# A change to a kernel

A Trainium2 kernel in Tile for eight cores. Each change is traced through the code before it is run; then its result is given, and at the end why.

## The inputs

From the reference program:

~~~python
D_MODEL = 1024
BATCH = 1
SEQ = 256
DEPTH = 1
MIX_WIDTH = D_MODEL
HEAD_DIM = 64
ATTN_WIDTH = MIX_WIDTH // 2
N_ATTN_HEADS = ATTN_WIDTH // HEAD_DIM
CONV_WIDTH = MIX_WIDTH - ATTN_WIDTH
CONV_GROUPS = 8
CONV_KERNEL = 31
MOBA_BLOCK = 256
MOBA_TOPK = 3
Q_CHUNK = 32
N_BUCKETS = 32
MAX_DISTANCE = 1024
FFN_HIDDEN = 2816
FFN_CONV = 3
EPS = 1e-6
NEG = -1e30
kernel_name = "hymba_moba_conformer_convffn_adaln"
_drawn_inputs = setup_float32
def setup_float32(seed: int = 0) -> dict:
    key = jax.random.key(0)
    ks = jax.random.split(key, 20)
    D, F = D_MODEL, FFN_HIDDEN
    n_in = 3 * ATTN_WIDTH + 2 * CONV_WIDTH
    nrm = jax.random.normal
    f32 = jnp.float32
    return {
        "x": nrm(ks[0], (BATCH, SEQ, D), f32),
        "c": nrm(ks[1], (BATCH, D), f32),
        "rel_bias": 0.5 * nrm(ks[2], (N_ATTN_HEADS, N_BUCKETS), f32),
        "ada_w": 0.5 * D ** -0.5 * nrm(ks[3], (DEPTH, D, 6 * D), f32),
        "ada_b": 0.02 * nrm(ks[4], (DEPTH, 6 * D), f32),
        "norm1_g": 1.0 + 0.05 * nrm(ks[5], (DEPTH, D), f32),
        "w_in": D ** -0.5 * nrm(ks[6], (DEPTH, D, n_in), f32),
        "q_norm_g": 1.0 + 0.05 * nrm(ks[7], (DEPTH, HEAD_DIM), f32),
        "k_norm_g": 1.0 + 0.05 * nrm(ks[8], (DEPTH, HEAD_DIM), f32),
        "conv_dw_w": CONV_KERNEL ** -0.5 * nrm(ks[9], (DEPTH, CONV_KERNEL, CONV_WIDTH), f32),
        "conv_dw_b": 0.02 * nrm(ks[10], (DEPTH, CONV_WIDTH), f32),
        "conv_norm_g": 1.0 + 0.05 * nrm(ks[11], (DEPTH, CONV_WIDTH), f32),
        "conv_norm_b": 0.02 * nrm(ks[12], (DEPTH, CONV_WIDTH), f32),
        "w_out": MIX_WIDTH ** -0.5 * nrm(ks[13], (DEPTH, MIX_WIDTH, D), f32),
        "norm2_g": 1.0 + 0.05 * nrm(ks[14], (DEPTH, D), f32),
        "w_up": D ** -0.5 * nrm(ks[15], (DEPTH, D, 2 * F), f32),
        "ffn_dw_w": FFN_CONV ** -0.5 * nrm(ks[16], (DEPTH, FFN_CONV, 2 * F), f32),
        "ffn_dw_b": 0.02 * nrm(ks[17], (DEPTH, 2 * F), f32),
        "w_down": F ** -0.5 * nrm(ks[18], (DEPTH, F, D), f32),
    }
def setup_float32(seed=0):
    import zlib
    import numpy as np
    out = dict(_drawn_inputs(seed))
    spreads = {}
    factors = {'rel_bias': 2.933,
     'ada_b': 2.775,
     'norm1_g': 6.585,
     'q_norm_g': 8.0,
     'k_norm_g': 8.0,
     'conv_dw_b': 8.0,
     'conv_norm_g': 7.189,
     'conv_norm_b': 29.733,
     'norm2_g': 3.757,
     'ffn_dw_b': 8.0}
    for name, (base, spread) in spreads.items():
        noise = np.random.default_rng([zlib.crc32(name.encode()), seed]).standard_normal(out[name].shape)
        drawn = base * np.exp(spread * noise) if base else spread * noise
        out[name] = __import__('jax').numpy.asarray(drawn.astype(out[name].dtype))
    for name, factor in factors.items():
        out[name] = (out[name] * factor).astype(out[name].dtype)
    return out
def setup_inputs():
    return {k: jnp.asarray(v).astype(jnp.bfloat16) for k, v in setup_float32(0).items()}
~~~

## The kernel

This version passes the check below.

~~~python
import numpy as np
import concourse.bass as bass
from concourse import mybir
AF = mybir.ActivationFunctionType
ALU = mybir.AluOpType
AX = mybir.AxisListType
BF = mybir.dt.bfloat16
FH = mybir.dt.float16
F32 = mybir.dt.float32
ALL8 = ("core_a", "core_b", "hbm")
BUCKET_STARTS = [0, 1, 2, 3, 4, 5, 6, 7, 8, 9, 10, 11, 12, 13, 14, 15, 16, 21, 27, 35, 46, 59, 77, 99, 128, 166, 216]
EPS = 1e-6
def input_shard_spec():
    return {
        "c": (None, ALL8),
        "rel_bias": (ALL8, None),
        "ada_w": (None, ALL8, None),
        "conv_dw_w": (None, None, ALL8),
        "conv_dw_b": (None, ALL8),
        "conv_norm_g": (None, ALL8),
        "conv_norm_b": (None, ALL8),
        "w_out": (None, None, ALL8),
        "w_down": (None, ALL8, None),
    }
def _onehot():
    import ml_dtypes
    oh = np.zeros((33, 384), np.float32)
    starts = np.array(BUCKET_STARTS)
    for j in range(384):
        d = j - 127
        oh[int(np.searchsorted(starts, d, side="right")) - 1 if d >= 0 else 32, j] = 1.0
    return oh.astype(ml_dtypes.bfloat16)
def _eye():
    import ml_dtypes
    return np.eye(128, dtype=np.float32).astype(ml_dtypes.bfloat16)
def kernel(tc, ins, outs):
    nc = tc.nc
    out = outs[0]
    V, S, G, T, SP = nc.vector, nc.scalar, nc.gpsimd, nc.tensor, nc.sync
    pid = SP.partition_id()
    oh_dram = nc.inline_tensor(_onehot(), name="t5_onehot")
    rank_dram = nc.inline_tensor(np.repeat(np.eye(8, dtype=np.float32)[:, None, :], 128, axis=1), name="rank_onehot")
    eye_dram = nc.inline_tensor(_eye(), name="eye128")
    ET = mybir.EngineType
    with tc.sbuf_pool(name="sb", bufs=1) as sb, tc.psum_pool(name="ps", bufs=1) as pp, tc.tile_pool(name="dr", bufs=1, space=bass.MemoryType.DRAM) as dr:
        with tc.manual_schedule(engines={ET.PE, ET.Activation, ET.DVE, ET.Pool, ET.SP}):
            body(tc, ins, out, V, S, G, T, SP, pid, sb, pp, dr, oh_dram, rank_dram, eye_dram)
def body(tc, ins, out, V, S, G, T, SP, pid, sb, pp, dr, oh_dram, rank_dram, eye_dram):
    def st(shape, dt, name):
        return sb.tile(shape, dt, name=name)
    def mm(name):
        return pp.tile([128, 512], F32, name=name, tag="mm", bufs=6)
    def sm(name):
        return pp.tile([128, 512], F32, name=name, tag="sm", bufs=2)
    def after(inst, *earlier):
        for e in earlier:
            tc.add_manual_dep(inst.ins, e.ins.name, mybir.DependencyInfo(mybir.DependencyClass.Sync, mybir.DependencyReason.DATA), reason="order")
        return inst
    c_t = st([128, 1], BF, "c_t")
    ada = st([128, 6144], BF, "ada")
    x_t = st([128, 2, 1024], BF, "x_t")
    eyeb = st([128, 128], BF, "eyeb")
    win = st([128, 8, 5, 64], BF, "win")
    stg1 = st([56, 128], BF, "stg1")
    stgA = st([16, 128], BF, "stgA")
    stgB = st([13, 128], BF, "stgB")
    stg3 = st([4, 704], BF, "stg3")
    oh = st([33, 384], BF, "oh")
    relc = st([33, 1], BF, "relc")
    rk = st([128, 8], F32, "rk")
    xo = st([128, 2, 128], BF, "xo")
    wout = st([128, 8, 128], BF, "wout")
    wup = st([128, 8, 2, 352], BF, "wup")
    wdn = st([128, 3, 1024], BF, "wdn")
    m1s = st([128, 16], F32, "m1s")
    m1r = st([128, 8, 16], F32, "m1r")
    m2s = st([128, 32], F32, "m2s")
    m2r = st([128, 8, 32], F32, "m2r")
    ys = st([128, 256], BF, "ys")
    yr = st([128, 8, 256], BF, "yr")
    zs = st([128, 256], BF, "zs")
    zr = st([128, 8, 256], BF, "zr")
    qs = st([128, 2], F32, "qs")
    qr = st([128, 8, 2], F32, "qr")
    CH = ((0, 96), (96, 96), (192, 64))
    PT = ((0, 192), (192, 64))
    hs = [st([128, 8, n], BF, f"hs{i}") for i, (_, n) in enumerate(CH)]
    hr = [st([128, 8, n], BF, f"hr{i}") for i, (_, n) in enumerate(CH)]
    fs = [st([n, 128], BF, f"fs{i}") for i, (_, n) in enumerate(CH)]
    fr = [st([n, 8, 128], BF, f"fr{i}") for i, (_, n) in enumerate(CH)]
    onef = st([128, 256], FH, "onef")
    V.memset(onef[:], 1.0)
    V.memset(relc[32:33, :], -1e30)
    V.memset(stgA[0:1, 0:64], 0.0)
    V.memset(stgB[:], 0.0)
    SP.dma_start(out=ada[:, 0:1024], in_=ins["ada_w"][0, :, 0:1024])
    S.dma_start(out=c_t[:], in_=ins["c"][0].rearrange("(p o) -> p o", o=1))
    S.preload_act_table_set("natural_log_exp_and_others")
    SP.dma_start(out=ada[:, 1024:2048], in_=ins["ada_w"][0, :, 1024:2048])
    S.dma_start(out=x_t[:, 0, :], in_=ins["x"][0, 0:128, :])
    SP.dma_start(out=x_t[:, 1, :], in_=ins["x"][0, 128:256, :])
    wi = ins["w_in"][0].rearrange("(k p) (j n) -> p k j n", p=128, j=5)[:, :, :, bass.ds(pid * 64, 64)]
    S.dma_start(out=eyeb[:], in_=eye_dram[:])
    S.dma_start(out=stg1[0:48, :], in_=ins["ada_b"][0].rearrange("(r f) -> r f", f=128))
    SP.dma_start(out=win[:, :, 2, :], in_=wi[:, :, 1, :])
    G.dma_start(out=stg1[48:56, :], in_=ins["norm1_g"][0].rearrange("(r f) -> r f", f=128))
    G.dma_start(out=oh[:], in_=oh_dram[:])
    G.dma_start(out=relc[0:32, :], in_=ins["rel_bias"][0].rearrange("(p o) -> p o", o=1))
    G.dma_start(out=stgA[0:1, 64:128], in_=ins["conv_dw_w"][0, 0:1, :])
    G.dma_start(out=stgA[1:16, :].rearrange("s (two c) -> s two c", two=2), in_=ins["conv_dw_w"][0, 1:31, :].rearrange("(s two) c -> s two c", two=2))
    fpar = st([128, 6, 4], F32, "fpar")
    mhalf = st([128, 2], F32, "mhalf")
    G.memset(fpar[:], 0.0)
    G.memset(mhalf[:], -0.5)
    o64 = st([128, 64], BF, "o64")
    bd = st([128, 128], BF, "bd")
    oneb = st([128, 128], BF, "oneb")
    ok1 = st([128, 1], BF, "ok1")
    epst = st([128, 1], F32, "epst")
    lnb = st([128, 1], F32, "lnb")
    lsc = st([128, 1], F32, "lsc")
    ainp = st([128, 288], FH, "ainp")
    V.memset(epst[:], EPS)
    V.memset(oneb[:], 1.0)
    V.memset(o64[:], 1.0 / 64)
    V.memset(ok1[:], 1.0 / 1024)
    V.memset(ainp[:, 0:32], 0.0)
    V.memset(bd[:], 0.0)
    V.memset(bd[0:64, 0:64], 1.0 / 64)
    V.memset(lnb[0:64, :], EPS)
    V.memset(lnb[64:128, :], 1.0)
    V.memset(lsc[0:64, :], -0.5)
    V.memset(lsc[64:128, :], -1.0)
    def warm(n, w=256):
        p = mm("warm")
        for _ in range(n):
            T.matmul(p[:, 0:w], lhsT=onef[:, 0:128], rhs=onef[:, 0:w], start=True, stop=True)
    with tc.collective(
        replica_groups=[list(range(8))],
        shared_outs=[m1r[:], m2r[:], yr[:], zr[:], qr[:], *[t[:] for t in hr], *[t[:] for t in fr]],
        sems=14,
    ) as cc:
        sems = cc.sems
        def send(dst, src, i):
            n = cc.remote_dma_broadcast_einops(dst, src, remote_sem=sems[i], repeat="R p f -> S p R f")
            cc.wait_inc(sems[i], n, acquire=[dst])
        ce = st([128, 1], F32, "ce")
        cs = st([128, 1], FH, "cs")
        S.activation(ce[:], c_t[:], AF.Exp, scale=-1.0)
        V.tensor_scalar(out=ce[:], in0=ce[:], scalar1=1.0, scalar2=None, op0=ALU.add)
        V.reciprocal(ce[:], ce[:])
        V.tensor_tensor(out=cs[:], in0=c_t[:], in1=ce[:], op=ALU.mult)
        warm(14)
        psm = sm("psm")
        for i in range(16):
            T.matmul(psm[:, i:i + 1], lhsT=ada[:, i * 128:(i + 1) * 128], rhs=cs[:], start=True, stop=True)
        warm(6)
        m1 = V.tensor_copy(m1s[:], psm[:, 0:16])
        send(m1r[:], m1s[:], 0)
        after(SP.dma_start(out=win[:, :, 3, :], in_=wi[:, :, 4, :]), m1)
        SP.dma_start(out=win[:, :, 0, :], in_=wi[:, :, 0, :])
        SP.dma_start(out=win[:, :, 1, :], in_=wi[:, :, 3, :])
        SP.dma_start(out=win[:, :, 4, :], in_=wi[:, :, 2, :])
        G.dma_start(out=stgB[0:1, 0:64], in_=ins["q_norm_g"][:])
        G.dma_start(out=stgB[1:2, 0:64], in_=ins["k_norm_g"][:])
        G.dma_start(out=stgB[2:3, 64:128], in_=ins["conv_dw_b"][:])
        G.dma_start(out=stgB[3:4, 64:128], in_=ins["conv_norm_g"][:])
        G.dma_start(out=stgB[4:5, 64:128], in_=ins["conv_norm_b"][:])
        ps4 = sm("ps4")
        T.matmul(ps4[:, 0:384], lhsT=relc[:, 0:1].broadcast_to([33, 128]), rhs=oh[:], start=True, stop=True)
        par = st([128, 56], F32, "par")
        hpA = st([128, 16], BF, "hpA")
        cen = st([128, 64], FH, "cen")
        ps1 = sm("ps1")
        T.matmul(ps1[:, 64:80], lhsT=stgA[:], rhs=eyeb[0:16, 0:16], start=True, stop=True)
        T.matmul(ps1[:, 0:56], lhsT=stg1[:], rhs=eyeb[0:56, 0:56], start=True, stop=True)
        warm(10)
        sq = st([128, 2, 512], BF, "sq")
        sv = st([128, 2, 512], BF, "sv")
        ss = st([128, 2, 2], F32, "ss")
        rx = st([128, 2], F32, "rx")
        dgx = st([128, 2, 128], FH, "dgx")
        for a in range(2):
            S.activation(sq[:, a, :], x_t[:, a, 0:512], AF.Square, accum_out=ss[:, 0, a:a + 1])
            V.scalar_tensor_tensor(out=sv[:, a, :], in0=x_t[:, a, 512:1024], scalar=1.0, in1=x_t[:, a, 512:1024], op0=ALU.mult, op1=ALU.mult, accum_out=ss[:, 1, a:a + 1])
        tb = st([128, 384], BF, "tb")
        S.activation(tb[:], ps4[:, 0:384], AF.Copy)
        tdr = dr.tile([128 * 384], BF, name="tdr")
        SP.dma_start(out=tdr[:].rearrange("(p f) -> p f", f=384), in_=tb[:])
        V.tensor_tensor(out=rx[:], in0=ss[:, 0, :], in1=ss[:, 1, :], op=ALU.add)
        V.tensor_copy(par[:], ps1[:, 0:56])
        S.activation(rx[:], rx[:], AF.Ln, scale=1.0 / 1024, bias=epst[:])
        S.activation(rx[:], rx[:], AF.Exp, scale=-0.5)
        mod = st([128, 48], F32, "mod")
        s1 = st([128, 8], F32, "s1")
        V.tensor_reduce(out=mod[:, 0:16], in_=m1r[:].rearrange("p r c -> p c r"), op=ALU.add, axis=AX.X)
        for a in range(2):
            V.tensor_scalar(out=dgx[:, a, :], in0=eyeb[:], scalar1=rx[:, a:a + 1], scalar2=None, op0=ALU.mult)
        V.tensor_tensor(out=mod[:, 0:16], in0=mod[:, 0:16], in1=par[:, 0:16], op=ALU.add)
        V.scalar_tensor_tensor(out=s1[:], in0=mod[:, 8:16], scalar=1.0, in1=par[:, 48:56], op0=ALU.add, op1=ALU.mult)
        V.tensor_copy(hpA[:], ps1[:, 64:80])
        for h in range(2):
            V.tensor_scalar(out=cen[h * 64:(h + 1) * 64, :], in0=eyeb[h * 64:(h + 1) * 64, h * 64:(h + 1) * 64], scalar1=-1.0 / 64, scalar2=None, op0=ALU.add)
        V.tensor_copy(bd[64:128, 64:128], eyeb[64:128, 64:128])
        cw = st([128, 16, 64], FH, "cw")
        G.tensor_tensor(out=cw[:], in0=cen[:].rearrange("p (o b) -> p o b", o=1).broadcast_to([128, 16, 64]), in1=hpA[:].rearrange("p (a o) -> p a o", o=1).broadcast_to([128, 16, 64]), op=ALU.mult)
        pst = [mm(f"pst{g}") for g in range(4)]
        for k in range(8):
            for a in range(2):
                T.matmul(pst[k // 2][:, (k % 2) * 256 + a * 128:(k % 2) * 256 + (a + 1) * 128], lhsT=x_t[:, a, k * 128:(k + 1) * 128], rhs=dgx[:, a, :], start=True, stop=True)
        xn = st([128, 8, 256], FH, "xn")
        for k in range(8):
            src = pst[k // 2][:, (k % 2) * 256:(k % 2 + 1) * 256]
            if k // 2 % 2 == 0:
                V.tensor_scalar(out=xn[:, k, :], in0=src, scalar1=s1[:, k:k + 1], scalar2=mod[:, k:k + 1], op0=ALU.mult, op1=ALU.add)
            else:
                S.activation(xn[:, k, :], src, AF.Identity, scale=s1[:, k:k + 1], bias=mod[:, k:k + 1])
        SP.dma_start(out=ada[:, 2048:4096], in_=ins["ada_w"][0, :, 2048:4096])
        SP.dma_start(out=stgB[5:13, :], in_=ins["norm2_g"][0].rearrange("(r f) -> r f", f=128))
        wo = ins["w_out"][0]
        SP.dma_start(out=wout[0:64, :, :], in_=wo[0:512, :].rearrange("(r p) n -> p r n", p=64))
        SP.dma_start(out=stg3[0:3, :].rearrange("k (j n) -> k j n", j=2), in_=ins["ffn_dw_w"][0].rearrange("k (j n) -> k j n", j=2)[:, :, bass.ds(pid * 352, 352)])
        SP.dma_start(out=stg3[3:4, :].rearrange("k (j n) -> k j n", j=2), in_=ins["ffn_dw_b"][:].rearrange("k (j n) -> k j n", j=2)[:, :, bass.ds(pid * 352, 352)])
        biasT = st([128, 256], BF, "biasT")
        SP.dma_start(out=biasT[:], in_=tdr[127:127 + 128 * 383].rearrange("(p f) -> p f", f=383)[:, 0:256])
        SP.dma_start(out=ada[:, 4096:6144], in_=ins["ada_w"][0, :, 4096:6144])
        SP.dma_start(out=wout[64:128, :, :], in_=wo[512:1024, :].rearrange("(r p) n -> p r n", p=64))
        SP.dma_start(out=rk[:], in_=rank_dram[bass.ds(pid, 1), :, :].rearrange("o p f -> p (o f)"))
        SP.dma_start(out=xo[:], in_=ins["x"][0].rearrange("(a p) d -> p a d", p=128)[:, :, bass.ds(pid * 128, 128)])
        wu = ins["w_up"][0].rearrange("(k p) (j n) -> p k j n", p=128, j=2)[:, :, :, bass.ds(pid * 352, 352)]
        SP.dma_start(out=wup[:, :, 1, :], in_=wu[:, :, 1, :])
        SP.dma_start(out=wup[:, :, 0, :], in_=wu[:, :, 0, :])
        psK, psQ = mm("psK"), mm("psQ")
        def proj(ps, lo, ks):
            for k in ks:
                T.matmul(ps[:, 0:256], lhsT=win[:, k, lo:lo + 2, :].rearrange("p a b -> p (a b)"), rhs=xn[:, k, :], start=(k == 0), stop=(k == 7))
        ke = st([128, 256], BF, "ke")
        rke = st([128, 256], F32, "rke")
        sqq = st([64, 256], BF, "sqq")
        rq = st([64, 256], F32, "rq")
        qk = st([64, 2, 256], FH, "qk")
        e1 = st([128, 256], F32, "e1")
        for k in range(0, 8, 2):
            proj(psK, 2, range(k, k + 2))
            warm(1, 128)
        S.activation(e1[64:128, :], psK[64:128, 0:256], AF.Exp, scale=-1.0)
        S.activation(ke[0:64, :], psK[0:64, 0:256], AF.Square)
        V.tensor_scalar(out=ke[64:128, :], in0=e1[64:128, :], scalar1=1e30, scalar2=None, op0=ALU.min)
        proj(psQ, 0, range(5))
        pmK = sm("pmK")
        T.matmul(pmK[:, 0:256], lhsT=bd[:], rhs=ke[:], start=True, stop=True)
        S.activation(rke[:], pmK[:, 0:256], AF.Ln, bias=lnb[:])
        proj(psQ, 0, range(5, 8))
        S.activation(sqq[:], psQ[0:64, 0:256], AF.Square)
        S.activation(rke[:], rke[:], AF.Exp, scale=lsc[:])
        psm2 = sm("psm2")
        for i in range(16):
            T.matmul(psm2[:, i:i + 1], lhsT=ada[:, 2048 + i * 128:2048 + (i + 1) * 128], rhs=cs[:], start=True, stop=True)
        warm(2)
        pmQ = sm("pmQ")
        T.matmul(pmQ[0:64, 0:256], lhsT=o64[0:64, :], rhs=sqq[:], start=True, stop=True)
        S.activation(rq[:], pmQ[0:64, 0:256], AF.Ln, bias=epst[0:64, :])
        S.activation(rq[:], rq[:], AF.Exp, scale=-0.5)
        hpB = st([128, 13], F32, "hpB")
        ps2 = sm("ps2")
        gq = st([64, 1], F32, "gq")
        cvb = st([128, 1], FH, "cvb")
        cbb = st([128, 1], F32, "cbb")
        T.matmul(ps2[:, 0:13], lhsT=stgB[:], rhs=eyeb[0:13, 0:13], start=True, stop=True)
        V.tensor_copy(m2s[:, 0:16], psm2[:, 0:16])
        V.tensor_tensor(out=ainp[64:128, 30:286], in0=psQ[64:128, 0:256], in1=rke[64:128, :], op=ALU.mult)
        V.tensor_tensor(out=ainp[0:64, 31:287], in0=psQ[64:128, 0:256], in1=rke[64:128, :], op=ALU.mult)
        psV = mm("psV")
        v_t = st([128, 2, 64], BF, "v_t")
        for a in range(2):
            for k in range(8):
                T.matmul(psV[:, a * 64:(a + 1) * 64], lhsT=xn[:, k, a * 128:(a + 1) * 128], rhs=win[:, k, 4, :], start=(k == 0), stop=(k == 7))
        V.tensor_copy(hpB[:], ps2[:, 0:13])
        V.tensor_scalar(out=gq[:], in0=hpB[0:64, 0:1], scalar1=0.125, scalar2=None, op0=ALU.mult)
        V.tensor_copy(cvb[64:128, :], hpB[64:128, 2:3])
        V.scalar_tensor_tensor(out=qk[:, 0, :], in0=psK[0:64, 0:256], scalar=hpB[0:64, 1:2], in1=rke[0:64, :], op0=ALU.mult, op1=ALU.mult)
        V.scalar_tensor_tensor(out=qk[:, 1, :], in0=psQ[0:64, 0:256], scalar=gq[:], in1=rq[:], op0=ALU.mult, op1=ALU.mult)
        MI = (128, 128, 96)
        psf = sm("psf")
        for j in range(2):
            for i in range(3):
                m = MI[i]
                T.matmul(psf[0:m, (j * 3 + i) * 4:(j * 3 + i + 1) * 4], lhsT=stg3[:, j * 352 + i * 128:j * 352 + i * 128 + m], rhs=eyeb[0:4, 0:4], start=True, stop=True)
        for i in range(3):
            S.activation(fpar[0:MI[i], i:6:3, :], psf[0:MI[i], 0:24].rearrange("p (j c) -> p j c", c=4)[:, i:6:3, :], AF.Copy)
        S.activation(v_t[:], psV[:, 0:128].rearrange("p (a b) -> p a b", a=2), AF.Copy)
        fdg = st([128, 6, 3, 128], BF, "fdg")
        for j in (3, 4, 5, 2):
            G.tensor_tensor(out=fdg[:, j, :, :], in0=eyeb[:].rearrange("p (o b) -> p o b", o=1).broadcast_to([128, 3, 128]), in1=fpar[:, j, 0:3].rearrange("p (a o) -> p a o", o=1).broadcast_to([128, 3, 128]), op=ALU.mult)
        for j in (0, 1):
            for k in range(3):
                S.activation(fdg[:, j, k, :], eyeb[:], AF.Copy, scale=fpar[:, j, k:k + 1])
        psS, psT, psC = mm("psS"), mm("psT"), mm("psC")
        T.matmul(psS[:, 0:128], lhsT=biasT[:, 0:128], rhs=eyeb[:], start=True, stop=False)
        T.matmul(psS[:, 128:256], lhsT=biasT[:, 128:256], rhs=eyeb[:], start=False, stop=False)
        T.matmul(psS[:, 256:384], lhsT=biasT[:, 0:128], rhs=eyeb[:], start=False, stop=False)
        T.matmul(psT[:, 0:256], lhsT=eyeb[:], rhs=biasT[:, 0:256], start=True, stop=False)
        T.matmul(psT[:, 256:384], lhsT=eyeb[:], rhs=biasT[:, 0:128], start=False, stop=False)
        def conv(js):
            for j in js:
                T.matmul(psC[64:128, 0:256], lhsT=cw[:, j, :], rhs=ainp[:, 2 * j:2 * j + 256], start=(j == 0), stop=(j == 15))
        conv(range(4))
        T.matmul(ps2[64:128, 16:17], lhsT=cen[64:128, :], rhs=cvb[64:128, :], start=True, stop=True)
        V.tensor_copy(cbb[64:128, :], ps2[64:128, 16:17])
        conv(range(4, 5))
        T.matmul(psS[:, 0:128], lhsT=qk[:, 1, 0:128], rhs=qk[:, 0, 0:128], start=False, stop=False)
        T.matmul(psS[:, 128:384], lhsT=qk[:, 1, 128:256], rhs=qk[:, 0, :], start=False, stop=True)
        conv(range(5, 7))
        T.matmul(psT[:, 0:256], lhsT=qk[:, 0, 0:128], rhs=qk[:, 1, :], start=False, stop=False)
        T.matmul(psT[:, 256:384], lhsT=qk[:, 0, 128:256], rhs=qk[:, 1, 128:256], start=False, stop=False)
        conv(range(7, 14))
        nm = st([128, 2], F32, "nm")
        dn = st([128, 2, 128], BF, "dn")
        V.tensor_reduce(out=nm[:, 0:1], in_=psS[:, 0:128], op=ALU.max, axis=AX.X, negate=True)
        V.tensor_scalar(out=dn[:, 0, :], in0=eyeb[:], scalar1=nm[:, 0:1], scalar2=None, op0=ALU.mult)
        V.tensor_reduce(out=nm[:, 1:2], in_=psS[:, 128:384], op=ALU.max, axis=AX.X, negate=True)
        V.tensor_scalar(out=dn[:, 1, :], in0=eyeb[:], scalar1=nm[:, 1:2], scalar2=None, op0=ALU.mult)
        conv(range(14, 16))
        T.matmul(psT[:, 0:256], lhsT=oneb[:], rhs=dn[:].rearrange("p a b -> p (a b)"), start=False, stop=False)
        T.matmul(psT[:, 256:384], lhsT=oneb[:], rhs=dn[:, 1, :], start=False, stop=True)
        pT = st([128, 384], BF, "pT")
        csq = st([128, 256], BF, "csq")
        crs = st([128, 256], F32, "crs")
        S.activation(csq[64:128, :], psC[64:128, 0:256], AF.Square, bias=cbb[64:128, :])
        S.activation(pT[:], psT[:, 0:384], AF.Exp)
        pv = sm("pv")
        T.matmul(pv[64:128, 0:256], lhsT=o64[64:128, :], rhs=csq[64:128, :], start=True, stop=True)
        psm3 = mm("psm3")
        for i in range(16, 32):
            T.matmul(psm3[:, i - 16:i - 15], lhsT=ada[:, 2048 + i * 128:2048 + (i + 1) * 128], rhs=cs[:], start=True, stop=True)
        psY, psL = mm("psY"), sm("psL")
        T.matmul(psL[:, 0:1], lhsT=pT[:, 0:128], rhs=oneb[:, 0:1], start=True, stop=True)
        T.matmul(psL[:, 1:2], lhsT=pT[:, 128:256], rhs=oneb[:, 0:1], start=True, stop=False)
        T.matmul(psL[:, 1:2], lhsT=pT[:, 256:384], rhs=oneb[:, 0:1], start=False, stop=True)
        T.matmul(psY[0:64, 0:256], lhsT=v_t[:, 0, :], rhs=pT[:, 0:256], start=True, stop=False)
        T.matmul(psY[0:64, 128:256], lhsT=v_t[:, 1, :], rhs=pT[:, 256:384], start=False, stop=True)
        m2c = V.tensor_copy(m2s[:, 16:32], psm3[:, 0:16])
        send(m2r[:], m2s[:], 3)
        after(SP.dma_start(out=wdn[0:96, 2, :], in_=ins["w_down"][0, 256:352, :]), m2c)
        rl = st([128, 2], F32, "rl")
        dl = st([128, 2, 128], FH, "dl")
        V.reciprocal(rl[:], psL[:, 0:2])
        for a in range(2):
            V.tensor_scalar(out=dl[:, a, :], in0=eyeb[:], scalar1=rl[:, a:a + 1], scalar2=None, op0=ALU.mult)
        S.activation(crs[64:128, :], pv[64:128, 0:256], AF.Ln, bias=epst[64:128, :])
        S.activation(crs[64:128, :], crs[64:128, :], AF.Exp, scale=-0.5)
        S.preload_act_table_set("silu_and_others")
        cz = st([128, 256], F32, "cz")
        V.scalar_tensor_tensor(out=cz[64:128, :], in0=psC[64:128, 0:256], scalar=cbb[64:128, :], in1=crs[64:128, :], op0=ALU.add, op1=ALU.mult)
        yu = st([64, 256], F32, "yu")
        V.tensor_copy(yu[:], psY[0:64, 0:256])
        T.matmul(psL[0:64, 256:512], lhsT=onef[:, 0:64], rhs=dl[:].rearrange("p a b -> p (a b)"), start=True, stop=True)
        V.tensor_tensor(out=ys[0:64, :], in0=psL[0:64, 256:512], in1=yu[:], op=ALU.mult)
        send(yr[0:64, :, :], ys[0:64, :], 1)
        silu = S.activation(ys[64:128, :], cz[64:128, :], AF.Silu, scale=hpB[64:128, 3:4], bias=hpB[64:128, 4:5])
        send(yr[64:128, :, :], ys[64:128, :], 2)
        warm(8)
        psx = sm("psx")
        for a in range(2):
            T.matmul(psx[:, 128 + a * 128:128 + (a + 1) * 128], lhsT=xo[:, a, :], rhs=eyeb[:], start=True, stop=True)
        after(SP.dma_start(out=wdn[:, 0:2, :], in_=ins["w_down"][0, 0:256, :].rearrange("(k p) n -> p k n", p=128)), silu)
        V.tensor_reduce(out=mod[:, 16:48], in_=m2r[:].rearrange("p r c -> p c r"), op=ALU.add, axis=AX.X)
        V.tensor_tensor(out=mod[:, 16:48], in0=mod[:, 16:48], in1=par[:, 16:48], op=ALU.add)
        sh2 = st([128, 8], FH, "sh2")
        V.tensor_copy(sh2[:], mod[:, 24:32])
        V.scalar_tensor_tensor(out=mod[:, 32:40], in0=mod[:, 32:40], scalar=1.0, in1=hpB[:, 5:13], op0=ALU.add, op1=ALU.mult)
        gsel = st([128, 4, 8], F32, "gsel")
        gown = st([128, 4], F32, "gown")
        gs = st([128, 1], F32, "gs")
        V.tensor_tensor(out=gsel[:], in0=mod[:, 16:48].rearrange("p (a b) -> p a b", a=4), in1=rk[:].rearrange("p (o b) -> p o b", o=1).broadcast_to([128, 4, 8]), op=ALU.mult)
        V.tensor_reduce(out=gown[:], in_=gsel[:], op=ALU.add, axis=AX.X)
        V.tensor_tensor(out=gs[:], in0=gown[:, 0:1], in1=gown[:, 2:3], op=ALU.mult)
        xoT = st([128, 256], F32, "xoT")
        S.activation(xoT[:], psx[:, 128:384], AF.Copy)
        xs = st([128, 256], F32, "xs")
        V.tensor_scalar(out=xs[:], in0=xoT[:], scalar1=gown[:, 2:3], scalar2=None, op0=ALU.mult)
        dg2 = st([128, 128], FH, "dg2")
        V.tensor_scalar(out=dg2[:], in0=eyeb[:], scalar1=gown[:, 3:4], scalar2=None, op0=ALU.mult)
        psB = sm("psB")
        nB = st([128, 6], F32, "nB")
        V.memset(nB[:], 0.0)
        def shift(j):
            for i in range(3):
                m = MI[i]
                for k in range(8):
                    T.matmul(psB[0:m, j * 3 + i:j * 3 + i + 1], lhsT=wup[:, k, j, i * 128:i * 128 + m], rhs=sh2[:, k:k + 1], start=(k == 0), stop=(k == 7))
        warm(5)
        shift(0)
        warm(3)
        psO = mm("psO")
        for r in range(8):
            T.matmul(psO[:, 0:256], lhsT=wout[:, r, :], rhs=yr[:, r, :], start=(r == 0), stop=(r == 7))
        x2f = st([128, 256], F32, "x2f")
        def zsend(c):
            lo, n = CH[c]
            tok = slice(lo, lo + n)
            V.scalar_tensor_tensor(out=zs[:, tok], in0=psO[:, tok], scalar=gs[:], in1=xs[:, tok], op0=ALU.mult, op1=ALU.add)
            send(zr[:, :, tok], zs[:, tok], (4, 10, 13)[c])
        zsend(0)
        zsend(1)
        V.scalar_tensor_tensor(out=x2f[:], in0=psO[:, 0:256], scalar=gown[:, 0:1], in1=xoT[:], op0=ALU.mult, op1=ALU.add)
        zsend(2)
        x2h = st([128, 256], FH, "x2h")
        sq2 = st([128, 256], BF, "sq2")
        S.activation(sq2[:], x2f[:], AF.Square)
        V.tensor_copy(x2h[:], x2f[:])
        shift(1)
        warm(7)
        psr = sm("psr")
        for a in range(2):
            T.matmul(psr[:, a:a + 1], lhsT=sq2[:, a * 128:(a + 1) * 128], rhs=ok1[:], start=True, stop=True)
        V.tensor_scalar(out=qs[:], in0=psr[:, 0:2], scalar1=EPS / 8, scalar2=None, op0=ALU.add)
        send(qr[:], qs[:], 5)
        for i in range(3):
            V.tensor_scalar(out=nB[0:MI[i], i:6:3], in0=psB[0:MI[i], i:6:3], scalar1=-1.0, scalar2=None, op0=ALU.mult)
        hb = st([128, 6, 258], BF, "hb")
        for h in range(2):
            V.tensor_copy(hb[:, :, h], nB[:])
        wsum = st([128, 6], F32, "wsum")
        bp = st([128, 6], F32, "bp")
        V.tensor_reduce(out=wsum[:], in_=fpar[:, :, 0:3], op=ALU.add, axis=AX.X)
        V.tensor_tensor(out=bp[:], in0=wsum[:], in1=nB[:], op=ALU.mult)
        V.tensor_tensor(out=bp[:], in0=fpar[:, :, 3], in1=bp[:], op=ALU.subtract)
        r2 = st([128, 2], F32, "r2")
        dr2 = st([128, 2, 128], FH, "dr2")
        V.tensor_reduce(out=r2[:], in_=qr[:].rearrange("p r c -> p c r"), op=ALU.add, axis=AX.X)
        G.tensor_tensor(out=r2[:], in0=r2[:], in1=mhalf[:], op=ALU.pow)
        for a in range(2):
            V.tensor_scalar(out=dr2[:, a, :], in0=eyeb[:], scalar1=r2[:, a:a + 1], scalar2=None, op0=ALU.mult)
        rbc = st([128, 256], F32, "rbc")
        hid = [[st([128, PT[a][1]], BF, f"hid{a}{i}") for i in range(3)] for a in range(2)]
        sg = [[st([128, PT[a][1]], BF, f"sg{a}{i}") for i in range(3)] for a in range(2)]
        psU, pd = {}, {}
        G3, U3 = [(1, i) for i in range(3)], [(0, i) for i in range(3)]
        order = [U3[0], G3[0], U3[1], G3[1], U3[2], G3[2]]
        ut = [[st([128, PT[a][1]], F32, f"ut{a}{i}") for i in range(3)] for a in range(2)]
        def up(a, j, i, lo=None, n=None):
            m = MI[i]
            if (a, j, i) not in psU:
                psU[a, j, i] = mm(f"pu{a}{j}{i}")
            if lo is None:
                lo, n = PT[a]
            o = lo - PT[a][0]
            for k in range(8):
                T.matmul(psU[a, j, i][0:m, o:o + n], lhsT=wup[:, k, j, i * 128:i * 128 + m], rhs=zr[:, k, lo:lo + n], start=(k == 0), stop=(k == 7))
        def scale(a, j, i):
            m, jj = MI[i], j * 3 + i
            lo, n = PT[a]
            V.tensor_tensor(out=hb[0:m, jj, 2 + lo:2 + lo + n], in0=psU[a, j, i][0:m, 0:n], in1=rbc[0:m, lo:lo + n], op=ALU.mult)
        def conv3(a, j, i):
            m, jj = MI[i], j * 3 + i
            lo, n = PT[a]
            pc = (mm, sm)[j](f"pc{a}{jj}")
            for k in range(3):
                T.matmul(pc[0:m, 0:n], lhsT=fdg[0:m, jj, k, 0:m], rhs=hb[0:m, jj, k + lo:k + lo + n], start=(k == 0), stop=(k == 2))
            if j == 1:
                S.activation(sg[a][i][0:m, :], pc[0:m, 0:n], AF.Silu, bias=bp[0:m, jj:jj + 1])
            else:
                V.scalar_tensor_tensor(out=hid[a][i][0:m, :], in0=pc[0:m, 0:n], scalar=bp[0:m, jj:jj + 1], in1=sg[a][i][0:m, :], op0=ALU.add, op1=ALU.mult)
        def tapu(a, i):
            m = MI[i]
            lo, n = PT[a]
            S.activation(ut[a][i][0:m, :], hb[0:m, i, 2 + lo:2 + lo + n], AF.Identity, scale=fpar[0:m, i, 2:3], bias=bp[0:m, i:i + 1])
        def convu(a, i):
            m = MI[i]
            lo, n = PT[a]
            for k in (1, 0):
                V.scalar_tensor_tensor(out=ut[a][i][0:m, :], in0=hb[0:m, i, k + lo:k + lo + n], scalar=fpar[0:m, i, k:k + 1], in1=ut[a][i][0:m, :], op0=ALU.mult, op1=ALU.add)
        def gate(a, i):
            m = MI[i]
            V.tensor_tensor(out=hid[a][i][0:m, :], in0=ut[a][i][0:m, :], in1=sg[a][i][0:m, :], op=ALU.mult)
        def down(c, i):
            m = MI[i]
            lo, n = CH[c]
            a = c // 2
            lo -= PT[a][0]
            for hf in range(2):
                if i == 0:
                    pd[c, hf] = (mm, mm, sm)[c](f"pd{c}{hf}")
                for s in range(4):
                    d = hf * 512 + s * 128
                    T.matmul(pd[c, hf][:, s * n:(s + 1) * n], lhsT=wdn[0:m, i, d:d + 128], rhs=hid[a][i][0:m, lo:lo + n], start=(i == 0 and s == 0), stop=(i == 2 and s == 3))
        def ship(c):
            n = CH[c][1]
            for hf in range(2):
                dst = hs[c][:, hf * 4:(hf + 1) * 4, :].rearrange("p s f -> p (s f)")
                if c == 0 or hf == c - 1:
                    S.activation(dst, pd[c, hf][:, 0:4 * n], AF.Copy)
                else:
                    V.tensor_copy(dst, pd[c, hf][:, 0:4 * n])
            n = cc.remote_dma_broadcast_einops(hr[c][:], hs[c][:], remote_sem=sems[(6, 7, 11)[c]], rearrange="R P S F -> S P R F")
            cc.wait_inc(sems[(6, 7, 11)[c]], n, acquire=[hr[c][:]])
        for j, i in order[:2]:
            up(0, j, i, *CH[0])
        for j, i in order[:2]:
            up(0, j, i, *CH[1])
        for j, i in order[2:4]:
            up(0, j, i)
        pq = sm("pq")
        T.matmul(pq[:, 0:256], lhsT=onef[:, 0:128], rhs=dr2[:].rearrange("p a b -> p (a b)"), start=True, stop=True)
        S.activation(rbc[:], pq[:, 0:256], AF.Copy)
        for j, i in order[4:]:
            up(0, j, i)
        g, u = G3, U3
        def tail_u(a, i):
            if (a, i) in DVE_TAPS:
                convu(a, i)
                gate(a, i)
            else:
                conv3(a, 0, i)
        def head_u(a, i):
            if (a, i) in DVE_TAPS:
                tapu(a, i)
        DVE_TAPS = ()
        plan = (
            (scale, 0, *u[0]), (head_u, 0, 0), (scale, 0, *g[0]), (scale, 0, *u[1]), (head_u, 0, 1), (scale, 0, *g[1]), (scale, 0, *u[2]), (head_u, 0, 2), (scale, 0, *g[2]),
            (conv3, 0, *g[0]), (tail_u, 0, 0), (up, 1, *u[0]), (scale, 1, *u[0]), (conv3, 0, *g[1]), (tail_u, 0, 1), (up, 1, *g[0]), (scale, 1, *g[0]),
            (conv3, 0, *g[2]), (tail_u, 0, 2), (up, 1, *u[1]), (up, 1, *g[1]), (up, 1, *u[2]), (up, 1, *g[2]),
            (scale, 1, *u[1]), (scale, 1, *g[1]), (scale, 1, *u[2]), (scale, 1, *g[2]),
            (down, 0, 0), (down, 0, 1), (down, 0, 2), (ship, 0),
            (conv3, 1, *g[0]), (tail_u, 1, 0), (conv3, 1, *g[1]), (tail_u, 1, 1), (down, 1, 0), (down, 1, 1),
            (conv3, 1, *g[2]), (tail_u, 1, 2), (down, 1, 2), (ship, 1),
            (down, 2, 0), (down, 2, 1), (down, 2, 2), (ship, 2),
        )
        for f, *args in plan:
            f(*args)
        for c, (lo, n) in enumerate(CH):
            pf = mm(f"pf{c}")
            T.matmul(pf[0:n, 0:128], lhsT=x2h[:, lo:lo + n], rhs=eyeb[:], start=True, stop=False)
            for r in range(8):
                T.matmul(pf[0:n, 0:128], lhsT=hr[c][:, r, :], rhs=dg2[:], start=False, stop=(r == 7))
            last = V.tensor_copy(fs[c][:], pf[0:n, 0:128])
            send(fr[c][:], fs[c][:], (8, 9, 12)[c])
        for a, (lo, n) in enumerate(CH):
            after(SP.dma_start(out=out[0, lo:lo + n, :], in_=fr[a][:].rearrange("p r f -> p (r f)")), last)
~~~

## The check

Each version is built for the chip and then run in the instruction-level simulator with its race detector on. The run must end, and the outputs must be finite and agree with the reference within bounds. A version can fail by a data race, a semaphore race, a deadlock, NaN or inf, wrong values, a read of memory that it has not written, or a refusal by the build. The simulator fills memory that was never written with NaN and refuses most reads of bytes that still belong to an earlier tile. Tile gives a tile its slot at its first write; tiles of one tag take their slots in the order in which the code first writes them, while other ready work may be reordered; a deadlock over slots is found when the kernel is built.

## Change 1, to the kernel above

~~~diff
--- before.py
+++ after.py
@@ -82,7 +82,8 @@
     zr = st([128, 8, 256], BF, "zr")
     qs = st([128, 2], F32, "qs")
     qr = st([128, 8, 2], F32, "qr")
-    CH = ((0, 96), (96, 96), (192, 64))
+    CH = ((0, 128), (128, 64), (192, 64))
+    ZC = ((0, 96), (96, 96), (192, 64))
     PT = ((0, 192), (192, 64))
     hs = [st([128, 8, n], BF, f"hs{i}") for i, (_, n) in enumerate(CH)]
     hr = [st([128, 8, n], BF, f"hr{i}") for i, (_, n) in enumerate(CH)]
@@ -397,7 +398,7 @@
             T.matmul(psO[:, 0:256], lhsT=wout[:, r, :], rhs=yr[:, r, :], start=(r == 0), stop=(r == 7))
         x2f = st([128, 256], F32, "x2f")
         def zsend(c):
-            lo, n = CH[c]
+            lo, n = ZC[c]
             tok = slice(lo, lo + n)
             V.scalar_tensor_tensor(out=zs[:, tok], in0=psO[:, tok], scalar=gs[:], in1=xs[:, tok], op0=ALU.mult, op1=ALU.add)
             send(zr[:, :, tok], zs[:, tok], (4, 10, 13)[c])
@@ -496,9 +497,9 @@
             n = cc.remote_dma_broadcast_einops(hr[c][:], hs[c][:], remote_sem=sems[(6, 7, 11)[c]], rearrange="R P S F -> S P R F")
             cc.wait_inc(sems[(6, 7, 11)[c]], n, acquire=[hr[c][:]])
         for j, i in order[:2]:
-            up(0, j, i, *CH[0])
+            up(0, j, i, *ZC[0])
         for j, i in order[:2]:
-            up(0, j, i, *CH[1])
+            up(0, j, i, *ZC[1])
         for j, i in order[2:4]:
             up(0, j, i)
         pq = sm("pq")
@@ -516,7 +517,7 @@
         def head_u(a, i):
             if (a, i) in DVE_TAPS:
                 tapu(a, i)
-        DVE_TAPS = ()
+        DVE_TAPS = ((0,2),)
         plan = (
             (scale, 0, *u[0]), (head_u, 0, 0), (scale, 0, *g[0]), (scale, 0, *u[1]), (head_u, 0, 1), (scale, 0, *g[1]), (scale, 0, *u[2]), (head_u, 0, 2), (scale, 0, *g[2]),
             (conv3, 0, *g[0]), (tail_u, 0, 0), (up, 1, *u[0]), (scale, 1, *u[0]), (conv3, 0, *g[1]), (tail_u, 0, 1), (up, 1, *g[0]), (scale, 1, *g[0]),
~~~

### Trace

1. Hunks in order.
   - `CH` becomes (0,128),(128,64),(192,64). It reshapes `hs`, `hr`, `fs`, `fr`, `pd` and `pf`. The new `ZC` holds the old triple.
   - `zsend` reads `ZC`, touching `zs`, `zr`, sems 4/10/13.
   - The two split `up` loops read `ZC`, touching `psU[0,0,0]` and `psU[0,1,0]`.
   - `DVE_TAPS = ((0,2),)`: `tapu`, `convu`, `gate` run for a=0, i=2; `ut[0][2]` gets its first write; one `mm` tile, the one from `conv3(0,0,2)`, disappears.

2. Do the `zr` pieces still cover the reads? `zsend` writes 0..95, 96..191, 192..255. `up` reads 0..95, then 96..191, and later whole `PT[0]` = 0..191 and `PT[1]` = 192..255. In `up(0,j,i,96,96)`, `o` = 96, so columns 96..191 are written. Its `start=True` clears written-bits across the bank, but columns 0..95 are already finished, and the Trainium skill's PSUM page says the flag clears bits and not data. Closed.

3. Does `pd` fit? `down(0,i)`: n=128, s=0..3 write 0:128, 128:256, 256:384, 384:512, which is 512 fp32 = 2048 bytes, exactly one bank. Only (i=0, s=0) has `start`. At i=0, s=1..3 meet clear bits and overwrite; i=1,2 accumulate. c=1: n=64, `a = c // 2` = 0, `lo` = 128, so `hid[0][i][:,128:192]`, inside 192. c=2: a=1, `lo` = 192-192 = 0, 64 columns. All slices are legal.

4. `ship(0)` copies `pd[:,0:512]` into `hs[0][:,hf*4:(hf+1)*4,:]`, 4×128 = 512 elements. c=1 copies 256 into 4×64. The destination `hr[c]` is [128,8,n], matching the source in every c. The wait count is the value returned by the broadcast call, so no constant goes stale, and sems 6, 7, 11 each keep one message.

5. Final stage. c=0: `pf[0:128,0:128]`, `lhsT=x2h[:,0:128]`, 128 stationary columns; `hr[0][:,r,:]` likewise. `fs[0]` is [128,128], `fr[0]` [128,8,128], sem 8. c=1: 64 rows from 128; c=2: 64 from 192. Output rows 0..127, 128..191, 192..255 tile all 256, and 128 partitions are legal. `last` is still the c=2 copy, and `fr` is acquired by its own wait in `send`.

6. Is everything `tapu(0,2)` reads written? m=96, lo=0, n=192. It reads `hb[0:96,2,2:194]`, written just before by `scale(0,*u[2])`; `fpar[0:96,2,2:3]`, filled by the `i:6:3` copy for i=2; `bp[0:96,2:3]`, computed earlier on VectorE. `Identity` under `silu_and_others` is a filler function that the skill's ScalarE page places in every set. It fills all 192 columns of `ut[0][2]`.

7. `convu(0,2)`: k=1 reads `hb` 1:193, k=0 reads 0:192; columns 0 and 1 hold `nB`. Input and output `ut` are the identical access pattern, so in-place is element by element; both SBUF inputs start at partition 0. The sum is taps 2, 1, 0 plus `bp`, the same as the three `fdg` matmuls plus `bp`. Could the a=1 scale overwrite these columns? It writes 194:258; no overlap.

8. `gate` reads `sg[0][2][0:96,:]`, written by `(conv3, 0, *g[2])`, the plan entry directly before `tail_u`. It fills `hid[0][2]`, read by `down(0,2)` and `down(1,2)`. `fdg[:,2]` is still used by `conv3(1,0,2)`.

9. Could queues lock? ScalarE reaches `tapu` before the silu copies; it waits only for `scale(0,u2)`, which waits for `rbc`, an earlier ScalarE copy. VectorE at `convu` waits for `tapu`, and at `gate` for silu, fed by PE's `conv3(0,g2)`, needing `hb` from `scale(0,g2)`, earlier on VectorE. No cycle.

10. `mm` slots: first writes run pu000..pu012 (six), pc00, pu100, pc01, pu110, pu101, pu111, pu102, pu112, pd00, pd01. The six a=1 `up` tiles can all be resident; pd00 then needs pu100 or pc01 released, whose readers `scale(1,u0)` and `tail_u(0,1)` precede on VectorE. Later, pd00/pd01 are freed by `ship(0)` before the c=1 pair. `sm` keeps its sequence.

11. Space: token totals in `hs` and `hr` stay 256; `fs`, `fr` are unchanged per partition. `ut[0][2]` adds 768 bytes at most. Small growth at most.

12. No fault is found. The riskiest new access is `convu` updating `ut[0][2]` after ScalarE's write; it is a tracked dependency, complete through `out=ut[a][i][0:m, :]`. The full-bank `pd` is bounded at 512. The forecast is a pass.

Verdict before the run: it passes the check (chance of passing: 90 in 100).

### Result

The version passed the check.

## Why change 1 passed

A near version read memory that it had not written, or went out of bounds:

~~~text
concourse.bass_interp.WorkerFailure: Worker process crashed during simulation: 1 (exit code 1), 2 (exit code 1), 3 (exit code 1), 4 (exit code 1), 5 (exit code 1), 6 (exit code 1), 7 (exit code 1), 8 (exit code 1)
Worker 1 raised RuntimeError: Attempt to read data for sbuf tensor ut10_709 (id: 124) accessed memory that's uninitialized
(The other workers' errors are in this exception's `raised`, and on stderr.)
~~~

From that version to this one:

~~~diff
--- before.py
+++ after.py
@@ -83,5 +83,6 @@
     qs = st([128, 2], F32, "qs")
     qr = st([128, 8, 2], F32, "qr")
-    CH = ((0, 96), (96, 96), (192, 64))
+    CH = ((0, 128), (128, 64), (192, 64))
+    ZC = ((0, 96), (96, 96), (192, 64))
     PT = ((0, 192), (192, 64))
     hs = [st([128, 8, n], BF, f"hs{i}") for i, (_, n) in enumerate(CH)]
@@ -398,5 +399,5 @@
         x2f = st([128, 256], F32, "x2f")
         def zsend(c):
-            lo, n = CH[c]
+            lo, n = ZC[c]
             tok = slice(lo, lo + n)
             V.scalar_tensor_tensor(out=zs[:, tok], in0=psO[:, tok], scalar=gs[:], in1=xs[:, tok], op0=ALU.mult, op1=ALU.add)
@@ -497,7 +498,7 @@
             cc.wait_inc(sems[(6, 7, 11)[c]], n, acquire=[hr[c][:]])
         for j, i in order[:2]:
-            up(0, j, i, *CH[0])
+            up(0, j, i, *ZC[0])
         for j, i in order[:2]:
-            up(0, j, i, *CH[1])
+            up(0, j, i, *ZC[1])
         for j, i in order[2:4]:
             up(0, j, i)
@@ -517,5 +518,5 @@
             if (a, i) in DVE_TAPS:
                 tapu(a, i)
-        DVE_TAPS = ((0,0),(0,1),(0,2),(1,0))
+        DVE_TAPS = ((0,2),)
         plan = (
             (scale, 0, *u[0]), (head_u, 0, 0), (scale, 0, *g[0]), (scale, 0, *u[1]), (head_u, 0, 1), (scale, 0, *g[1]), (scale, 0, *u[2]), (head_u, 0, 2), (scale, 0, *g[2]),
~~~

The change could break most easily at `DVE_TAPS = ((0,2),)`. A pair listed there makes `tail_u` call `convu`, which reads `ut[a][i]` as `in1`. The only line that fills that tile first is `tapu`, reached through `head_u`.

The plan lists `(head_u, 0, 0)`, `(head_u, 0, 1)` and `(head_u, 0, 2)`, all for a=0. For (0,2) the entry follows `(scale, 0, *u[2])` and precedes `(tail_u, 0, 2)`. So `tapu` writes `ut[0][2][0:96, :]`, all 192 columns, from `hb[0:96, 2, 2:194]` before `convu` reads it.

The near version also listed (1,0). Its `(tail_u, 1, 0)` takes the same branch, but the plan holds no `head_u` for a=1, so nothing writes `ut[1][0]` before `convu` reads it. The message names `ut10_709`, which is that tile, as uninitialized. It does not name the instruction; by the code the first access to that tile is the `convu` step with k=1, which reads it as `in1`. Dropping (1,0) sends that pair back to `conv3`.

The rule comes from the message and the check: a read like this one, by VectorE of an SBUF tile that nothing has written, is refused. `CH`, `ZC` and the listed pairs (0,0) and (0,1) also differ between the two versions, but those two pairs have their `head_u` entries and the message names only the `ut10` tile.

On a chip. No chip run of this version is shown, and a pass in the simulator leaves that open.

The trace in hindsight. The forecast was right. Step 6 decided it: the (0,2) tile is filled by `tapu` from bytes that `scale(0,*u[2])` has written, and steps 7 and 8 carry it through `convu` and `gate`. No step that the forecast rests on is found false.

The recounts hold: 4×128 = 512 fp32 in a `pd` bank, `hb` columns 2:194 and 194:258, and 192×4 = 768 bytes for `ut[0][2]`.

The pass settles that the slots of step 10 do not deadlock and that step 9 has no cycle. Step 10 is wrong in one detail: with six slots, all six a=1 `up` tiles are resident only once `pc01` has given up its slot, so `pc01` is then no alternative for `pd00`. It also leaves out `pd01`, which needs one more release; `scale(1,g0)`, the reader of `pu110`, precedes on VectorE as well. No run shows which slots the two take.

To carry over. When a list selects which pairs take an alternative path, check for each listed pair that the plan contains the entry that initialises its buffer (`head_u`) as well as the one that consumes it (`tail_u`).
